# Hybrid layer: two gated FFNs, S5 scan and neighbourhood attention

A Trainium2 kernel in Tile, and a series of changes to it. Each change is traced through the code, then its result is given.

The kernel runs a first gated FFN over 1280 tokens, an S5 scan and attention as mixers, and a second gated FFN whose up projection uses seven block products. Weights stream mainly through three `ws` buffers and are split into a high and a low float32r half, so that `mm3` forms each product from three matmuls. Python generators in the queues `hi` and `bg` emit side work, such as `mods_rest`, `bias_prep` and `s5_prep`, whenever `pump` or `drain` advances them between matmul groups. Hidden activations go out to `hd1` and `hd` in DRAM and come back into rooms that `hid_need` and `hid_load` fill. Tracked semaphores order the engines, and tiles of one tag share its `bufs` slots in the order of their first writes.

## The inputs

The reference program's inputs, by name, type and shape:

~~~text
x: float32 [1, 1024, 1024]
c: float32 [1, 1024]
ctx: float32 [1, 256, 1024]
c_ctx: float32 [1024]
w_ada: float32 [1, 1024, 9216]
b_ada: float32 [1, 9216]
ln_g: float32 [1, 3, 1024]
ln_b: float32 [1, 3, 1024]
ffn1_w_up: float32 [1, 1024, 5632]
ffn1_w_down: float32 [1, 2816, 1024]
w_in: float32 [1, 1024, 2048]
na_rpb: float32 [1, 8, 15, 31]
s5_a_re: float32 [1, 2, 32, 64]
s5_a_im: float32 [1, 2, 32, 64]
s5_log_dt: float32 [1, 2, 32]
s5_b_re: float32 [1, 2, 32, 64, 16]
s5_b_im: float32 [1, 2, 32, 64, 16]
s5_c_re: float32 [1, 2, 32, 16, 64]
s5_c_im: float32 [1, 2, 32, 16, 64]
s5_d: float32 [1, 32, 16]
s5_w_glu: float32 [1, 512, 512]
s5_b_glu: float32 [1, 512]
w_out: float32 [1, 1024, 1024]
ffn2_w_up: float32 [1, 1024, 5632]
ffn2_w_down: float32 [1, 2816, 1024]
~~~

## The kernel

This version passes the check below. Parts that the changes do not touch are left out, as marked.

~~~python
import math
from contextlib import ExitStack
import numpy as np
import concourse.bass as bass
import concourse.tile as tile
from concourse import mybir
from concourse._compat import with_exitstack
from concourse.masks import make_identity
F32 = mybir.dt.float32
F32R = mybir.dt.float32r
I32 = mybir.dt.int32
AF = mybir.ActivationFunctionType
ALU = mybir.AluOpType
AX = mybir.AxisListType
PSUM = bass.MemoryType.PSUM
DRAM = bass.MemoryType.DRAM
D = 1024
KD = D // 128
T = 1024
TC = 256
FF = 2816
NF = FF // 128
ROWS = 16
COLS = 64
NH = 8
NG = 32
NCL = 128
NCC = 32
NPOS = NCC + NCL
NST = NPOS + NCC
ALPHA = 2.0 ** 0.25
EPS = 1e-6
NWS = 3
NB = 640
NHX = 2368
NLAT = 5
TAIL = 8
BIG = 1e30
S5W = 7 * 128 + 4 * NPOS
O_WF, O_WB, O_T, O_1F, O_2F, O_1B, O_2B = [i * 128 for i in range(7)]
O_C = 7 * 128
O_S = O_C + 2 * NPOS
@with_exitstack
def hybrid_layer(ctx: ExitStack, tc: tile.TileContext, I, out, dbg=None, stop=99):
# ... lines 45 to 47 left out
    V, S, G = nc.vector, nc.scalar, nc.gpsimd
    dq = nc.sync
    base = ctx.enter_context(tc.tile_pool(name="base", bufs=1))
    slot = ctx.enter_context(tc.tile_pool(name="slot", bufs=1))
    wp = ctx.enter_context(tc.tile_pool(name="wp", bufs=2))
    work = ctx.enter_context(tc.tile_pool(name="work", bufs=2))
    ps = ctx.enter_context(tc.tile_pool(name="ps", bufs=1, space=PSUM))
    dram = ctx.enter_context(tc.tile_pool(name="dram", bufs=1, space=DRAM))
    ctx.enter_context(tc.manual_schedule())
    cnt = [0]
    def nm(s):
        cnt[0] += 1
        return f"{s}_{cnt[0]}"
# ... lines 61 to 65 left out
    def bank(kind="m"):
        turn[kind] = turn.get(kind, -1) + 1
        i = banks[kind][turn[kind] % len(banks[kind])]
        return ps.tile([128, 512], F32, name=nm("pb"), tag=f"pb{i}")
    hi, bg, left = [], [], [0.0]
    def pump(us):
        left[0] = min(left[0], 0.0) + us
        for q in (hi, bg):
            for g in list(q):
# ... lines 75 to 83 left out
                if q is bg and q:
                    break
    def drain(*qs):
        for q in qs or (hi, bg):
            while q:
                try:
                    next(q[0])
                except StopIteration:
                    q.pop(0)
    def finish(g):
        while g in hi:
            try:
                next(hi[0])
            except StopIteration:
                hi.pop(0)
    def ztile():
        return work.tile([128, 1024], F32, name=nm("z"), tag="z", bufs=4)
    def half(tag):
        return work.tile([128, 512], F32, name=nm(tag), tag=tag, bufs=2)
    def rowt():
        return work.tile([128, 1024], F32, name=nm("row"), tag="row", bufs=3)
    def small(shape, tag, bufs=2):
        return work.tile(shape, F32, name=nm(tag), tag=tag, bufs=bufs)
    def slott(tag, shape, dt=F32):
        return slot.tile(shape, dt, name=nm(tag), tag=tag)
    def split(h, l, src):
        S.activation(h, src, AF.Copy)
        V.tensor_tensor(l, src, h.bitcast(F32), op=ALU.subtract)
    up1 = [I["wu1"][i] for i in range(2 * NF)]
    BACK = [f + j for f in range(NF - 2, -1, -2) for j in range(2)]
# ... lines 114 to 122 left out
    def item(us, f):
        for u in us:
            last_use[u] = len(items)
        items.append((max(us), f))
    def plain(aps):
        for ap in aps:
            u = len(units)
            units.append(ap)
            for j in range(2):
                item((u,), lambda u=u, j=j: wst[u][:, j * 512:(j + 1) * 512])
# ... lines 133 to 135 left out
        def s1():
            r = sums_of[ua] = rowt()
            V.tensor_tensor(r[:, 0:512], h(ug, 0), h(ug, 1), op=ALU.add)
            return r[:, 0:512]
        def s2():
            r = sums_of[ua][:, 512:1024]
            V.tensor_tensor(r, sums_of[ua][:, 0:512], h(ua, 0), op=ALU.subtract)
            return r
        def s3():
            r = sums_of[ua][:, 0:512]
            V.tensor_tensor(r, h(ug, 0), h(ua, 0), op=ALU.subtract)
            return r
        def s4():
            r = sums_of.pop(ua)[:, 512:1024]
            V.tensor_tensor(r, h(ua, 1), r, op=ALU.subtract)
            return r
        return {1: ((ua,), lambda: h(ua, 0)), 2: ((ua,), lambda: h(ua, 1)), 3: ((ua,), s4), 4: ((ug,), lambda: h(ug, 1)),
                5: ((ug,), s1), 6: ((ua,), s2), 7: ((ua, ug), s3)}
    ORDER = [(0, 1), (0, 2), (1, 1), (1, 2), (0, 5), (1, 5), (0, 6), (1, 6), (0, 4), (1, 4), (0, 7), (0, 3), (1, 7), (1, 3)]
    ORDER += [(f, i) for f in range(2, NF) for i in (1, 5, 6, 2, 7, 4, 3)]
    plain(up1 + up1[:2 * NLAT] + down(1, True) * 2 + col("wu", 4) + wv[:2] + col("wu", 4) + wv[2:] + wv)
    for i in range(4):
        plain([I["wq"][i], I["wk"][i]])
    plain(col("wg", 2) + col("wo", 8) * 2)
    U_ITEMS = WO_END = len(items)
    U2 = len(units)
    for f in range(NF):
        units += [I["wu2"][2 * f], I["wu2"][2 * f + 1]]
    sv = [seven(U2 + 2 * f) for f in range(NF)]
    for f, i in ORDER:
        item(*sv[f][i])
    DOWN = len(items)
    plain(col("wd2", NF) + down(2, False))
    def w_next(margin):
        u = pos[0]
        if u >= len(units) or (margin and u >= barred[0]):
            return False
        b = home[u][0] if u in home else turn_w[0] % NWS
        if b in owner and last_use[owner[b]] >= pos[1] - margin:
            assert margin, (u, b)
            return False
        if u in home:
            w = home[u][1]
        else:
            turn_w[0] += 1
            w = wp.tile([128, 1024], F32, name=nm("ws"), tag="ws", bufs=NWS)
# ... lines 182 to 186 left out
    def w_dma(n):
        while pos[0] < min(n, len(units)):
            assert w_next(0)
    ringed = set()
    ready = {}
    def source(i, need=True):
        if i not in ready and i < len(items):
            u, f = items[i]
            if not need and (u >= pos[0] or i < U_ITEMS or i >= DOWN):
                return
            w_dma(u + 1)
            ready[i] = f()
        return ready.get(i)
    def w_split(n, must):
        while pos[1] < min(n, len(items)):
            i = pos[1]
            if i not in apart and len(ringed) >= 4:
                assert i >= must, i
                break
            if items[i][0] >= barred[0] and i >= must:
                break
            src = source(i)
            if i in apart:
                wh, wl = apart.pop(i)
            else:
                ringed.add(i)
                wh = wp.tile([128, 512], F32R, name=nm("wh"), tag="wh", bufs=4)
                wl = wp.tile([128, 512], F32R, name=nm("wl"), tag="wl", bufs=4)
# ... lines 215 to 219 left out
    def take(n=1):
# ... lines 221 to 226 left out
        while w_next(2):
            pass
        return [wsp.pop(j) for j in range(i, i + n)]
    def dump(name, ap):
        if name in dbg:
            nc.sync.dma_start(dbg[name], ap)
    modl = base.tile([128, 9, KD], F32, name="modl")
    modc = base.tile([128, 5, KD], F32, name="modc")
    bada = base.tile([128, 9, KD], F32, name="bada")
    lnc = base.tile([128, 3, 2, KD], F32, name="lnc")
    xe = slott("XE", [128, 4, 1024])
    cb = I["c2"]
    def c_row(i):
        dq.dma_start(xe[:, i, :], bass.AP(tensor=cb.tensor, offset=cb.offset + i * D, ap=[[0, 128], [1, D]]))
        S.activation(xe[:, i, :], xe[:, i, :], AF.Silu)
# ... lines 242 to 244 left out
    def mod_load(m, k):
        w = mod_room[nload[0] % len(mod_room)]
        nload[0] += 1
        dq.dma_start(w, I["wada"][m * KD + k])
        return w
    xs, ws1 = [], []
    def x_load(k):
        x = ztile()
        dq.dma_start(x, I["xT"][k, :, 0:T])
        xs.append(x)
    def k_load(k):
        ws1.extend(mod_load(m, k) for m in range(2))
        x_load(k)
# ... lines 258 to 263 left out
    ident = base.tile([128, 128], F32, name="ident")
    make_identity(nc, ident)
    mhalf = base.tile([128, 1], F32, name="mhalf")
    G.memset(mhalf, -0.5)
    sgn = base.tile([128, 1], F32, name="sgn")
    V.memset(sgn[0:64], 1.0)
    V.memset(sgn[64:128], -1.0)
    scr = rowt()
    def mod_tile(w, m, k, lat, cx):
        for on, c, acc in ((lat, 0, modl), (cx, 1, modc)):
            if on:
                V.scalar_tensor_tensor(scr, w, 1.0, xe[:, c, :], op0=ALU.mult, op1=ALU.mult,
                                       accum_out=acc[:, m, k:k + 1])
    def mm3(p, wh, wl, xh, xl, first, last):
        mm(p, lhsT=wh, rhs=xh, start=first, stop=False)
        mm(p, lhsT=wh, rhs=xl, start=False, stop=False)
        mm(p, lhsT=wl, rhs=xh, start=False, stop=last)
    def by_feature(w, X, chunks, kind, after, tick=None):
        ps_ = []
        for c, (c0, n) in enumerate(chunks):
            p = bank(kind)[:, :n]
            for k in range(KD):
                wh, wl = w[k // 4]
                s = slice((k % 4) * 128, (k % 4 + 1) * 128)
                mm3(p, wh[:, s], wl[:, s], X[0][k][:, c0:c0 + n], X[1][k][:, c0:c0 + n], k == 0, k == KD - 1)
                if tick is not None and k % 2:
                    tick()
            after(c, p)
# ... lines 292 to 294 left out
    def flush():
        while sub:
            sub.pop(0)()
    def gate(a, g, h, l):
        t = half("hid")[:, :a.shape[-1]]
        S.activation(t, g, AF.Silu)
        V.tensor_tensor(t, a, t, op=ALU.mult)
        S.activation(h, t, AF.Copy)
        sub.append(lambda: V.tensor_tensor(l, t, h.bitcast(F32), op=ALU.subtract))
    def token_major(nf, nt, src, evac, us, tails=(2, 2), kinds="mm", beside=()):
        beside = iter(beside)
        for hf, tail in enumerate(tails):
            b = [bank(kinds[hf]) for _ in range(nt)]
            f = 0
            while f < nf:
                n = 1 if f < nf - tail else nf - f
                if n == 1 and tail > ahead[0] and nf - tail - f <= 4:
                    ahead[0] += 1
                ws = take(n)
# ... lines 314 to 328 left out
    def norm(affine=None):
        st = {}
        def half_done(t, hf, z):
            if hf == 0:
                st[t] = small([128, 2, 6], "st", 5)
            if hf == 1 and affine is not None:
                V.bn_stats(st[t][:, 1, :], z)
                affine(t, *stat(t))
            else:
                sub.append(lambda: V.bn_stats(st[t][:, hf, :], z))
        def stat(t):
            mv = small([128, 2], "mv", 5)
            V.bn_aggr(mv, st[t])
            rs = small([128, 1], "rs", 5)
            V.tensor_scalar(rs, mv[:, 1:2], EPS, None, op0=ALU.add)
            G.tensor_tensor(rs, rs, mhalf, op=ALU.pow)
            return mv, rs
        def rest(zs, done):
            mvs = []
            for t in range(len(zs)):
                mvs.append(stat(t))
                yield 0.3
            for t, (mv, rs) in enumerate(mvs):
                V.tensor_scalar(zs[t], zs[t], mv[:, 0:1], rs, op0=ALU.subtract, op1=ALU.mult)
                done(t, zs[t])
                yield 1.6
        return half_done, rest
    def transposed(zs, X, c0, g):
        n = len(zs) * 128
        for k0 in range(0, KD, 2):
            ks = (k0, k0 + 1)
            bs, xs = [bank("T")[:, :n] for _ in ks], [half("hid")[:, :n] for _ in ks]
# ... lines 361 to 379 left out
    def row_load(r, i, scale=None):
        src = I["lnr"]
        dq.dma_start(r, bass.AP(tensor=src.tensor, offset=src.offset + i * D, ap=[[0, 128], [1, D]]))
    xh1 = dram.tile([10, 128, 1024], F32, name="xh1")
    xh2 = dram.tile([8, 128, 1024], F32, name="xh2")
    def parts(p, q, m, n):
        size = p.shape[1] // n
        v = [p[:, i * n:(i + 1) * n] for i in range(min(size, 2 * m))]
        v += [q[:, i * n:(i + 1) * n] for i in range(2 * m - len(v))]
        return v[:m], v[m:]
    def x_block(m=KD, n=NB):
        return parts(slott("X", [128, 12 * NB], F32R), slott("XT", [128, 4 * NB], F32R), m, n)
    CH = ((0, 512), (512, 512), (1024, 256))
    NT = T + TC
    xa, xb_, xc = slott("X", [128, 12 * NB], F32R), slott("XT", [128, 4 * NB], F32R), slott("HA", [128, 16 * NB], F32R)
    xp = [t[:, i * NT:(i + 1) * NT] for t, n in ((xa, 6), (xb_, 2), (xc, 8)) for i in range(n)]
    X = xp[0::2], xp[1::2]
    hb0 = slott("HB", [128, 6 * NB], F32R)
# ... lines 398 to 403 left out
    def grow(k, units):
        for u in range(units):
            for kk in range(sofar[u], k + 1):
                wh, wl = wsp[2 * u + kk // 4]
                s = slice((kk % 4) * 128, (kk % 4 + 1) * 128)
                for p, (c0, n) in zip(pb8[u], CH):
                    mm3(p, wh[:, s], wl[:, s], X[0][kk][:, c0:c0 + n], X[1][kk][:, c0:c0 + n], kk == 0, kk == KD - 1)
            sofar[u] = k + 1
    rest_of = None
    for k in range(KD):
        if k + 2 < KD:
            k_load(k + 2)
        w_dma((2, 3, 4, 4, 4, 4, 5, 6)[k])
# ... lines 417 to 430 left out
        rest_of = lambda k=k, xt=xt: V.tensor_tensor(X[1][k][:, 0:T], xt, X[0][k][:, 0:T].bitcast(F32), op=ALU.subtract)
    rest_of()
    grow(KD - 1, 4)
    for i in range(8):
        wsp.pop(i)
    pos[2] = 8
    w_split(12, 0)
    started = ((pb8[0], pb8[1]), (pb8[2], pb8[3]))
    c_row(1)
    dq.dma_start(lnc, I["lnc"])
    bglu = base.tile([128, 4], F32, name="bglu")
    dq.dma_start(bglu, I["bglu"])
    gA = base.tile([128, 2, 2, KD], F32, name="gA")
    gB = base.tile([128, 2, KD], F32, name="gB")
    rows = {}
    def mods_rest():
        todo = [(m, k, lat, cx) for m, lat, cx in
                ((0, 0, 1), (1, 0, 1), (2, 1, 1), (3, 1, 1), (4, 1, 1), (5, 1, 0), (6, 1, 0), (7, 1, 0), (8, 1, 0))
                for k in range(KD)]
        mod_room[:] = mod_room[0:4]
        ws = [mod_load(*t[:2]) for t in todo[:4]]
        yield None
        for i, (m, k, lat, cx) in enumerate(todo):
            mod_tile(ws.pop(0), m, k, lat, cx)
            if i + 4 < len(todo):
                ws.append(mod_load(*todo[i + 4][:2]))
            yield 1.35 * (lat + cx)
            if m == 1 and k in (2, 3):
                zc.append(ztile().rearrange("p (k t) -> p k t", k=4))
                dq.dma_start(zc[-1], I["xT"][k * 4 - 8:k * 4 - 4, :, T:NT].rearrange("k p t -> p k t"))
            if (m, k) == (1, KD - 1):
                V.tensor_tensor(modc[:, 0:2, :], modc[:, 0:2, :], bada[:, 0:2, :], op=ALU.add)
                yield from x_ctx()
                ready_c.append(True)
            if (m, k) == (2, KD - 1):
                V.tensor_tensor(modl[:, 2, :], modl[:, 2, :], bada[:, 2, :], op=ALU.add)
                V.tensor_tensor(modc[:, 2, :], modc[:, 2, :], bada[:, 2, :], op=ALU.add)
                yield None
                rows["g2"] = row_from_cols(modl[:, 2, :], 0.5)
                rows["g2c"] = row_from_cols(modc[:, 2, :], 0.5)
        V.tensor_tensor(modl[:, 3:9, :], modl[:, 3:9, :], bada[:, 3:9, :], op=ALU.add)
        V.tensor_tensor(modc[:, 3:5, :], modc[:, 3:5, :], bada[:, 3:5, :], op=ALU.add)
        def affine(g, i, sh, sc):
            V.tensor_tensor(g[:, 0, :], lnc[:, i, 0, :], sc, op=ALU.mult)
            V.tensor_tensor(g[:, 1, :], lnc[:, i, 1, :], sc, op=ALU.mult)
            V.tensor_tensor(g[:, 1, :], g[:, 1, :], sh, op=ALU.add)
        affine(gA[:, 0], 0, modl[:, 3, :], modl[:, 4, :])
        affine(gA[:, 1], 0, modc[:, 3, :], modc[:, 4, :])
        affine(gB, 1, modl[:, 6, :], modl[:, 7, :])
        yield 2
    ready_c = []
    zc = []
    def x_ctx():
        for k in range(0, KD, 4):
            z4 = zc[k // 4]
            for i in range(4):
                j = k + i
                S.activation(z4[:, i], z4[:, i], AF.Identity, scale=modc[:, 1, j:j + 1], bias=modc[:, 0, j:j + 1])
                split(X[0][j][:, T:NT], X[1][j][:, T:NT], z4[:, i])
            yield 1.7
    hd1 = [dram.tile([128, 2, NT], F32, name=f"h1d{f}") for f in range(NF)]
    staged = [0]
    def gate_out(f, c, a, g):
        c0, n = CH[c]
        w = stage[staged[0] % len(stage)]
        staged[0] += 1
        h, l = w[:, 0:n], w[:, n:2 * n]
        gate(a, g, h, l)
        sub.append(lambda: G.dma_start(hd1[f][:, :, c0:c0 + n],
                                       w[:, 0:2 * n].bitcast(F32).rearrange("p (i t) -> p i t", i=2)))
    def up_first():
        lat, cx = ((0, CH[0]), (1, CH[1])), ((2, CH[2]),)
        def unit_pair(f, cs, us):
            ch = [c for _, c in cs]
            a = by_feature(take(2), X, ch, "m", lambda c, p: (pump(us), flush()))
            by_feature(take(2), X, ch, "m", lambda c, p: (pump(us), flush(), gate_out(f, cs[c][0], a[c], p)))
        for f, (a, g) in enumerate(started):
            for c in range(2):
                flush()
                gate_out(f, c, a[c], g[c])
        for f in range(len(started), NF):
            if f == NLAT:
                while not ready_c:
                    next(bg[0])
            unit_pair(f, lat if f < NLAT else lat + cx, 3.5)
        hid_need(0, 2)
        for f in range(NLAT):
            unit_pair(f, cx, 0.8)
        flush()
    def ln1_done(t0):
        def f(t, z):
            dq.dma_start(xh1[t0 + t], z)
            dump(f"xh1_{t0 + t}", z)
        return f
    s5m = dram.tile([NG, 128, S5W], F32, name="s5m")
    e5 = dram.tile([NG, 16, 240], F32, name="e5")
    r8 = base.tile([128, 2, NG], F32, name="r8")
    def s5_prep():
        AR, AI, EC, ES, BE = 0, 9, 18, 26, 34
        xe2 = slott("XE", [128, 4096])
        par = xe2[:, 0:2304].rearrange("p (d g c) -> p d g c", d=2, g=NG)
        V.memset(xe2[:, 0:2304], 0.0)
        def pv(c, n=1):
            return par[:, :, :, c:c + n].rearrange("p d g c -> p c (d g)")
        T0, T1 = rowt(), xe2[:, 2304:4096]
        zt = T0
        zi = [0]
        def t64(n=1):
            zi[0] += n
            return zt[:, (zi[0] - n) * 64:zi[0] * 64]
        def tt(o, a, b, op):
            V.tensor_tensor(o, a, b, op=op)
        def ts(o, a, c1, op1, c2=None, op2=None):
            if op2 is None:
                V.tensor_scalar(o, a, c1, None, op0=op1)
            else:
                V.tensor_scalar(o, a, c1, c2, op0=op1, op1=op2)
# ... lines 548 to 552 left out
        MAG = 1.5 * 2.0 ** 23
# ... lines 554 to 671 left out
        def coeffs(n):
            t = small([128, 4, 4, 16], "cbt")
            dq.dma_start(t, I["s5c"][:, n % 2, n // 2 * 4:n // 2 * 4 + 4])
            return t
        c8 = ztile().rearrange("p (i x k) -> p i x k", i=2, k=8)
        V.memset(c8[:, 0, :, 0:1], 1.0)
        V.memset(c8[:, 1, :, 0:1], 0.0)
# ... lines 679 to 695 left out
        for it in range(16):
# ... lines 697 to 702 left out
            def pc(c, sh):
                return pb[:, :, c:c + 1].to_broadcast(sh)
# ... lines 705 to 707 left out
            def pw(c, js, n):
                return pb[:, :, c:c + 9][:, :, js, None].to_broadcast([128, 4, n, 16])
            def cw(t, n):
                return t[:, :, None, :].to_broadcast([128, 4, n, 16])
            def sgn_mul(o, a, b):
                V.scalar_tensor_tensor(o, a, sgn, b, op0=ALU.mult, op1=ALU.mult)
            def temp():
                return bank("q")[:, 0:512].rearrange("p (g j c) -> p g j c", g=4, j=8)
# ... lines 716 to 747 left out
            def pwb(c):
                return pb[:, :, c:c + 8][:, :, jb, None].to_broadcast([128, 4, 8, 16])
# ... lines 750 to 758 left out
            C = zD.rearrange("p (g k) -> p g k", g=4)
# ... lines 760 to 782 left out
            def rest(b=b, d=d, kt=kt, dst=dst, C=C, Sn=Sn, zC=zC):
# ... lines 784 to 790 left out
                E = small([128, 15, 16], "E5", 1)
# ... lines 792 to 804 left out
    rp = dram.tile([NH, 31, 31], F32, name="rp")
    ur = dram.tile([NH, ROWS, 31, 16], F32, name="ur")
    ub = dram.tile([2, NH, ROWS, 496], F32, name="ub")
    bd = dram.tile([NH, 8, ROWS, 880], F32, name="bd")
    def bias_prep():
        yield None
        yield None
        z = ztile()
        V.memset(z[0:NH, :], 0.0)
        z3 = z[0:NH, 0:961].rearrange("p (c r) -> p c r", c=31)[:, :, 8:23]
# ... lines 815 to 821 left out
        for r in range(ROWS):
            dq.dma_start(ur[:, r], rp[:, :, 15 - r:31 - r])
            if r % 4 == 3:
                yield None
        u = ztile()
        dq.dma_start(u[:, 0:496], ur.rearrange("h r c k -> (h r) (c k)"))
        for _ in range(8):
# ... lines 829 to 839 left out
    if stop == 0:
        bg += [mods_rest(), bias_prep(), s5_prep()]
        drain()
        dump("s5m", s5m)
        dump("ub", ub.rearrange("v h r x -> v (h r) x"))
        dump("r8", r8)
        return
    bg += [mods_rest(), s5_prep()]
    hi.append(bias_prep())
    def rows_in(zs, src, n):
        for t in range(n):
            zs.append(slott(f"A{t}", [128, 1024]))
            dq.dma_start(zs[t], src[t])
            yield None
    xms = []
    def rows_x(t0, ts):
        zs = [ztile() for t in ts]
        for t, z in zip(ts, zs):
            dq.dma_start(z, xh1[t])
        yield None
        yield None
        yield from transposed(zs, xms[0], ts[0] * 128, gA[:, 0])
    def xm_a():
        xms.append(x_block())
        yield from rows_x(0, range(3))
        yield from rows_x(3, range(3, 5))
    tiles_of = lambda t, n: [t[:, i * NT:(i + 1) * NT] for i in range(n)]
    hb1 = slott("HB", [128, 6 * NB], F32R)
    rB, rX, rT, rA = tiles_of(hb1, 3), tiles_of(xa, 6), tiles_of(xb_, 2), tiles_of(xc, 8)
    steps = [(b, f) for b in range(2) for f in list(range(NF)) + BACK]
    rooms, nrooms = [], []
    rooms.append(dict(enumerate(rB + rX + rT + rA + rB)))
    rooms[0].update({("again", f): r for f, r in zip((2, 0, 1), (rT[1], rX[5], rT[0]))})
    r11 = [rB[1], rB[2], rA[7], rB[0], rA[5], rA[6], rA[3], rA[4], rA[1], rA[2], rA[0]]
    rooms.append({f: r11[f % 11] for f in range(NF)})
    late = [f for f in BACK if f < 11]
    rooms[1].update({("again", f): rooms[1][g] for f, g in zip(late, [f for f in BACK if f >= 11])})
    loads, held = [], {}
    for n, (b, f) in enumerate(steps):
        if held.get(id(rooms[b][f])) == (b, f) and (b, f) not in [l[1] for l in loads if l[4]]:
            loads[[l[1] for l in loads].index((b, f))][3] = n
            continue
        if ("again", f) in rooms[b] and n >= 2 * NF * b + NF:
            r = rooms[b][("again", f)]
            loads.append([n, (b, f), r, n, True])
# ... lines 885 to 889 left out
    for n, key in enumerate(steps):
        where[n] = [l[2] for l in loads if l[1] == key and l[0] <= n][-1]
    last_of = []
    for i, l in enumerate(loads):
        last_of.append(max([m[3] for m in loads[:i] if m[2] is l[2]], default=-1))
    issued = [0]
    def hid_need(n, ahead_by):
        while issued[0] < len(loads):
            need, (b, f), r = loads[issued[0]][:3]
            if need > n + ahead_by or last_of[issued[0]] >= n:
                assert need > n
                return
            dq.dma_start(r.bitcast(F32).rearrange("p (i t) -> p i t", i=2), hd1[f][:, :, b * NB:(b + 1) * NB])
            issued[0] += 1
    up_first()
    zs = []
    hi.append(rows_in(zs, I["xt"], 5))
    step_n, where_now = [-1], {}
    for b in range(2):
        if b == 1:
            zs = zn
            drain(bg)
            hi.append(xm_a())
        half_done, rest = norm()
        half_, seen = [0], set()
        def hidden1(i, t):
            f = BACK[i] if half_[0] else i
            if (half_[0], f) not in seen:
                seen.add((half_[0], f))
                step_n[0] += 1
                hid_need(step_n[0], 9)
                where_now[f] = where[step_n[0]]
            v = where_now[f].rearrange("p (i t) -> p i t", i=2)
            return [v[:, j, t * 128:(t + 1) * 128] for j in range(2)]
        def evac(hf, t, p):
            z = zs[t][:, hf * 512:(hf + 1) * 512]
            g = rows["g2c" if b == 1 and t >= 3 else "g2"]
            V.tensor_tensor(p, p, g[:, hf * 512:(hf + 1) * 512], op=ALU.mult)
            V.scalar_tensor_tensor(z, z, ALPHA, p, op0=ALU.mult, op1=ALU.add)
            half_done(t, hf, z)
            if t == 4:
                half_[0] = 1 - hf
        token_major(NF, 5, hidden1, evac, 2.4)
        hi.append(rest(zs, ln1_done(5 * b)))
        if b == 0:
            zn = []
            hi.append(rows_in(zn, I["xt"][5:10], 5))
    drain(bg)
    if stop == 1:
        drain()
        return
    MIX = ((0, 384), (384, 256))
    xms.append(parts(slott("HA", [128, 16 * NB], F32R), None, KD, NB))
    def xm_b():
        yield from transposed(zs[0:3], xms[1], 0, gA[:, 0])
        yield from transposed(zs[3:5], xms[1], 384, gA[:, 1])
    hi.append(xm_b())
    usd = dram.tile([4, 128, 8, NST], F32, name="usd")
# ... lines 948 to 950 left out
    def u_proj(b):
        for ct in range(4):
            o = us4[ct][:, :, NCC:NPOS].rearrange("p s (r c) -> p c s r", c=8)
            def ev(c, p):
                if b == 1 and c == 1:
                    i = p.rearrange("p (k s) -> p s k", s=8)
                    S.activation(us4[ct][:, :, 0:NCC], i, AF.Copy)
# ... lines 958 to 966 left out
    qd = dram.tile([4, 2, 128, T], F32, name="qd")
    kd = dram.tile([4, 2, 128, T + TC], F32, name="kd")
    vd = dram.tile([10, 128, 512], F32, name="vd")
    def fill():
        for b in range(2):
            ps_ = [bank("f") for _ in range(5)]
            for k in range(KD):
                wh, wl = take(1)[0]
                for t in range(5):
# ... lines 976 to 978 left out
                    mm(ps_[t], lhsT=h, rhs=wl, start=False, stop=False)
                    mm(ps_[t], lhsT=l, rhs=wh, start=False, stop=k == KD - 1)
                if k < KD - 1:
                    yield
            for t in range(0, 5, 2):
# ... lines 984 to 990 left out
        for ct in range(4):
            for dst, sc in ((qd, -0.125), (kd, 1.0)):
                w = take(2)
                for b in range(2):
                    for c, (c0, n) in enumerate(MIX):
                        if dst is qd and b == 1 and c == 1:
                            continue
                        def ev(_, p):
# ... lines 999 to 1008 left out
    for _ in range(done):
        next(fills)
        pump(3.2)
    drain()
    u_proj(1)
    GS = [slott(f"A{t}", [128, 1024]) for t in range(4)]
# ... lines 1015 to 1020 left out
    def s5_load(g):
        dq.dma_start(mats[g % 3], s5m[g])
        ct, gi = divmod(g, 8)
        dq.dma_start(uts[g % 4], bass.AP(tensor=usv.tensor, offset=usv.offset + (ct * 128 + gi * 16) * 8 * NST,
                                         ap=[[NST, 8], [8 * NST, 16], [1, NST]]))
    def s5_in(g):
        M, ut = mats[g % 3], uts[g % 4]
        x = xb[g] = bank("x")
        mm(x[:, 0:NPOS], lhsT=M[:, O_WF:O_WF + 128], rhs=ut[:, 0:NPOS], start=True, stop=True)
        mm(x[:, NPOS:2 * NPOS], lhsT=M[:, O_WB:O_WB + 128], rhs=ut[:, NST - NPOS:NST][:, ::-1],
           start=True, stop=True)
    def s5_scan(g):
        M, x = mats[g % 3], xb[g][:, 0:2 * NPOS]
        C, Sn = M[:, O_C:O_C + 2 * NPOS], M[:, O_S:O_S + 2 * NPOS]
        z = ztile()
        a, b, h = [z[:, i * 320:(i + 1) * 320] for i in range(3)]
        V.tensor_tensor(a, x, C, op=ALU.mult)
# ... lines 1038 to 1073 left out
    for g in range(NG):
        if g % 8 == 0:
            ysb = ztile().rearrange("p (t c) -> p t c", t=8)
        ab = s5_scan(g)
        while done < begun + (nfill - begun) * (g + 1) // NG:
# ... lines 1079 to 1090 left out
    def g_split(ct):
        split(gh[ct], gl[ct], GS[ct])
# ... lines 1093 to 1096 left out
    for _ in fills:
        pass
    g_split(3)
    if stop == 2:
# ... lines 1101 to 1111 left out
    TK = T + TC
# ... lines 1113 to 1157 left out
    A = {}
    def scores(n):
# ... lines 1160 to 1167 left out
        for o, sl in ((lambda i: pw[i], ks), (lambda i: pc[:, i * TC:(i + 1) * TC], slice(T, T + TC))):
            for i in range(2):
                q, kh, kl = heads[hp][i]
                mm(o(i), lhsT=q[:, qs], rhs=kh[:, sl], start=True, stop=False)
                mm(o(i), lhsT=q[:, qs], rhs=kl[:, sl], start=False, stop=True)
        zs = [ztile() for _ in range(2)]
        A[n] = dict(hp=hp, j=j, nk=nk, st=st, zs=zs, pc=pc, kt=c0 // 8)
        for i in range(2):
# ... lines 1176 to 1185 left out
    def sums(n):
        st = A[n]["st"]
        V.tensor_tensor(st[:, 8:10], st[:, 4:6], st[:, 6:8], op=ALU.add)
        V.reciprocal(st[:, 10:12], st[:, 8:10])
# ... lines 1190 to 1218 left out
    def take_o(n):
        a = A[n]
        a["y"] = small([128, 256], "cbt")[:, 0:128]
        for i in range(2):
            S.activation(a["y"][:, i * 64:(i + 1) * 64], ob[:, n % 2 * 128 + i * 64:n % 2 * 128 + (i + 1) * 64],
                         AF.Copy, scale=a["st"][:, 10 + i:11 + i])
    def turn_o(n):
        nc.tensor.transpose(oy[:, 0:128], A[n]["y"], ident)
    def take_y(n):
        a = A[n]
        tk = slice(a["j"] * 128, (a["j"] + 1) * 128)
        S.activation(yn[0][a["hp"]][:, tk], oy[:, 0:128], AF.Copy)
    def take_l(n):
        a = A.pop(n)
        tk = slice(a["j"] * 128, (a["j"] + 1) * 128)
        V.tensor_tensor(yn[1][a["hp"]][:, tk], oy[:, 0:128],
                        yn[0][a["hp"]][:, tk].bitcast(F32), op=ALU.subtract)
    NA = 32
    def on(f, n):
        if 0 <= n < NA:
            f(n)
    ysh = [(hb[:, f * T:(f + 1) * T] if f < 3 else ha[:, 8 * T:9 * T]).bitcast(F32R) for f in range(4)]
    ysl, zz = [], {}
    def resid(ts):
        for t in ts:
            o = {0: me[:, 0:1024], 1: zx[:, 0:1024], 2: zx[:, 1024:2048], 4: me[:, 2048:3072], 5: me[:, 3072:4096]}
            zz[t] = o[t] if t in o else ztile()
            dq.dma_start(zz[t], xh1[t])
        yield None
# ... lines 1248 to 1279 left out
    for n in range(NA):
        if n % 8 == 2 and n // 8 < 3:
            heads[n // 8 + 1] = pair_load(n // 8 + 1)
        if n % 8 == 3 and n // 8 < 3:
            sides[n // 8 + 1] = side_load(n // 8 + 1)
        if n == 24:
# ... lines 1286 to 1291 left out
    def last_steps():
        for n in range(NA, NA + 5):
            step(n)
            yield
        rows["g5"] = row_from_cols(modl[:, 5, :], 1.0, "y")
        hi.append(resid((4, 5, 6, 7)))
        yield
    if stop == 3:
        list(last_steps())
        drain()
        if dbg:
            for i in range(2):
# ... lines 1304 to 1311 left out
    BL = (b1[0:4] + b1[8:12], b1[4:8] + b1[12:16])
# ... lines 1313 to 1315 left out
    xf = dram.tile([4, 128, 1024], F32, name="xf")
    hd = [dram.tile([128, 2048], F32, name=f"hd{f}") for f in range(NF)]
# ... lines 1318 to 1339 left out
    def more_units():
        finish(left1)
        hx = slott("HX", [128, NHX])
        uw.extend([hx[:, 0:1024], hx[:, 1024:2048]])
        for u in range(U2, U2 + 2 * NF):
            if (u - U2) % 5 < 2:
                home[u] = (f"hx{(u - U2) % 5}", uw[(u - U2) % 5])
# ... lines 1347 to 1350 left out
    def normed(t, mv, rs):
        def go():
            z = zz[4 + t]
            V.tensor_scalar(z, z, mv[:, 0:1], rs, op0=ALU.subtract, op1=ALU.mult)
            dq.dma_start(xh2[4 + t], z)
        scaled.append(go)
    for b in range(2):
        def src(f, t):
            s = slice((4 * b + t) * 128, (4 * b + t + 1) * 128)
            return (ysh[f][:, s], ysl[f][:, s]) if f < 4 else (yn[0][f - 4][:, s], yn[1][f - 4][:, s])
        half_done, rest = norm(normed if b else None)
        def evac(hf_, t, p):
# ... lines 1363 to 1368 left out
            half_done(t, hf_, z)
            if b and hf_ == 0 and t == 3:
                more_units()
        if b:
# ... lines 1373 to 1375 left out
        if b == 0:
# ... lines 1377 to 1379 left out
            hi.append(left1)
    drain()
    ahead[0] = 4
    ht = slott("HB", [128, 6 * NB])
# ... lines 1384 to 1394 left out
    RB = {1: (BL[0][0:4], BL[1][0:4]), 2: (BL[0][4:8], BL[1][4:8]), 5: pair(hp[0:8]),
          3: pair(hp[8:16]), 6: pair(hp[16:20] + ap_[0:4]), 4: pair(ap_[4:8] + spare)}
    zr = [zz[t] for t in range(4, 8)]
    def turned_z(k):
        b = bank("h")
        for t, x in enumerate(zr):
            nc.tensor.transpose(b[:, t * 128:(t + 1) * 128], x[:, k * 128:(k + 1) * 128], ident)
        return b
    def right1(ks):
        bs = [turned_z(k) for k in ks]
        for k, b in zip(ks, bs):
            V.scalar_tensor_tensor(t1f[k], b, gB[:, 0, k:k + 1], x11[k], op0=ALU.mult, op1=ALU.subtract)
        for k in ks:
            split(RB[5][0][k], RB[5][1][k], t1f[k])
# ... lines 1409 to 1416 left out
    def right3():
        for k in range(4):
            V.tensor_tensor(x21[k], x21[k], t1f[k], op=ALU.subtract)
        for k in range(4):
            split(RB[4][0][k], RB[4][1][k], x21[k])
# ... lines 1422 to 1431 left out
    def prod(p, w, X):
        wh, wl = w
        for k in range(4):
            s = slice(k * 128, (k + 1) * 128)
            mm3(p, wh[:, s], wl[:, s], X[0][k], X[1][k], k == 0, k == 3)
    later2 = []
    def settle():
        now, later2[:] = list(later2), []
        for g in now:
            try:
                next(g)
                later2.append(g)
            except StopIteration:
                pass
    def gated(f):
        s = st2.pop(f)
        zA, zB = s["A"], s["B"]
        V.tensor_tensor(zA, zA, zB, op=ALU.mult)
        o = hring[f % 2]
        S.activation(o[:, 0:1024].bitcast(F32R), zA, AF.Copy)
        yield
        V.tensor_tensor(o[:, 1024:2048].bitcast(F32R), zA, o[:, 0:1024], op=ALU.subtract)
        yield
        G.dma_start(hd[f], o)
    bfree = [4, 5, 0, 1, 2, 3]
    def take_bank(s, i):
        n = bfree.pop(0)
        s[i] = ps.tile([128, 512], F32, name=nm("pb"), tag=f"pb{n}"), n
    def add(o, s, i, x, done=True):
        V.tensor_tensor(o, s[i][0], x, op=ALU.add)
        if done:
            bfree.append(s.pop(i)[1])
    def product(f, i):
        settle()
        w = take()[0]
        s = st2.setdefault(f, {})
        take_bank(s, i)
        prod(s[i][0], w, RB[i])
        if i == 1:
            s["A"] = ztile()
            S.activation(s["A"][:, 0:512], s[1][0], AF.Copy)
            bfree.append(s.pop(1)[1])
        if i == 7:
            s["B"] = ztile()
        A, B = s.get("A"), s.get("B")
        lo, hi_ = slice(0, 512), slice(512, 1024)
        if i == 6:
            add(A[:, hi_], s, 6, A[:, lo])
            s["u2"] = True
        if i in (2, 6) and 2 in s and "u2" in s:
            add(A[:, lo], s, 2, A[:, lo])
        if i == 7:
            add(B[:, hi_], s, 7, A[:, hi_])
            add(A[:, hi_], s, 5, A[:, hi_], False)
            s["u3"] = True
        if i in (4, 7) and 4 in s and "u3" in s:
            add(B[:, lo], s, 4, B[:, hi_])
            add(B[:, hi_], s, 5, B[:, hi_])
# ... lines 1490 to 1506 left out
    def room_add(t, lo, hi_):
        hid_room.extend(t[:, i * 1024:(i + 1) * 1024] for i in range(lo, hi_))
# ... lines 1509 to 1511 left out
    def hid_load(b, f):
        if f < len(hid_room):
            t = hid_room[f]
            hid2[f] = t.rearrange("p (i t) -> p i t", i=2)
            dq.dma_start(hid2[f].bitcast(F32), hd[f].rearrange("p (i t) -> p i t", i=2)[:, :, b * 512:(b + 1) * 512])
    nprod = 0
    for f, i in ORDER:
        product(f, i)
        nprod += 1
        ramp(nprod)
        if f == NF - 1:
            if i == 2:
                for j in range(4):
# ... lines 1525 to 1541 left out
    for i in range(5):
        apart[len(items) - 5 + i] = free[i][:, 0:512], free[i][:, 512:1024]
        if i < 4:
            apart[DOWN + 2 * NF - 4 + i] = apart[len(items) - 5 + i]
    def resid2(zs):
        for z in zs:
            V.tensor_tensor(z, z, rows["g1"], op=ALU.mult)
            yield 1.2
            V.tensor_tensor(z, z, rows["b1"], op=ALU.add)
            yield 1.2
    def setup2():
# ... lines 1553 to 1557 left out
        for b in range(2):
            for t in range(4):
                z = ztile() if b == 0 else slott(f"A{t}", [128, 1024])
                dq.dma_start(z, xh2[4 * b + t])
                z2.append(z)
# ... lines 1563 to 1570 left out
    def updated(b, t, hf, p):
        c = slice(hf * 512, (hf + 1) * 512)
        z = z2[4 * b + t][:, c]
        V.tensor_tensor(p, p, rows["g8"][:, c], op=ALU.mult)
        V.scalar_tensor_tensor(z, z, ALPHA, p, op0=ALU.mult, op1=ALU.add)
        return z
    def ln3_done(t, z):
        V.tensor_tensor(z, z, fin[0], op=ALU.mult)
        V.tensor_tensor(z, z, fin[1], op=ALU.add)
        dq.dma_start(out[t], z)
    half_done, rest = norm()
    acc = [[bank("d") for _ in range(2)] for _ in range(4)]
    LAST = 2
    for f in range(NF - LAST + 1):
        n = 1 if f < NF - LAST else LAST
        if f == NF - LAST - 1:
            ahead[0] = 8
        ws = take(2 * n)
        for t in range(4):
            for i in range(n):
                h, l = hidden(f + i, t)
                for hf in range(2):
                    wh, wl = ws[2 * i + hf]
                    mm(acc[t][hf], lhsT=h, rhs=wh, start=f + i == 0, stop=False)
                    mm(acc[t][hf], lhsT=h, rhs=wl, start=False, stop=False)
                    mm(acc[t][hf], lhsT=l, rhs=wh, start=False, stop=f + i == NF - 1)
            if n > 1:
                for hf in range(2):
                    half_done(t, hf, updated(0, t, hf, acc[t][hf]))
        if f + 6 < NF:
            hid_load(0, f + 6)
        if 5 <= f:
# ... lines 1603 to 1615 left out
    def follow():
        for f in range(NF - LAST - 4, NF):
            hid_load(1, f)
            yield
    token_major(NF, 4, hidden, lambda hf, t, p: half_done(t, hf, updated(1, t, hf, p)), 2.0, (2, TAIL), "dd", follow())
    drain()
def layout(inp):
    a = {k: np.asarray(v) for k, v in inp.items()}
    asc = np.ascontiguousarray
    r = {}
    x = a["x"][0]
    perm = (np.arange(ROWS)[None, :] * COLS + np.arange(COLS)[:, None]).reshape(-1)
    xp = x[perm]
    both = np.concatenate([xp, a["ctx"][0]], 0)
    r["xT"] = asc(both.T.reshape(KD, 128, T + TC))
    r["xt"] = asc(both.reshape(10, 128, D))
    r["c2"] = asc(np.stack([a["c"][0], a["c_ctx"]]))
    r["wada"] = asc(a["w_ada"][0].T.reshape(72, 128, D))
    r["bada"] = asc(a["b_ada"][0].reshape(9, KD, 128).transpose(2, 0, 1))
    lgb = np.stack([a["ln_g"][0], a["ln_b"][0]], 1)
    r["lnc"] = asc(lgb.reshape(3, 2, KD, 128).transpose(3, 0, 1, 2))
    r["lnr"] = asc(lgb.reshape(6, D))
    for i in (1, 2):
        w = a[f"ffn{i}_w_up"][0].reshape(KD, 128, 2, NF, 128)
        r[f"wu{i}"] = asc(w.transpose(3, 2, 1, 0, 4).reshape(2 * NF, 128, 1024))
        r[f"wd{i}"] = asc(a[f"ffn{i}_w_down"][0].reshape(NF, 128, 1024))
    w = a["w_in"][0].reshape(KD, 128, 4, 4, 128).transpose(2, 3, 1, 0, 4).reshape(4, 4, 128, 1024)
    r["wq"], r["wk"], r["wu"] = asc(w[0]), asc(w[1]), asc(w[3])
    r["wv"] = asc(a["w_in"][0][:, 1024:1536].reshape(4, 2, 128, 512).transpose(0, 2, 1, 3).reshape(4, 128, 1024))
    w = np.roll(a["w_out"][0], 512, 0)
    r["wo"] = asc(w.reshape(4, 2, 128, 2, 512).transpose(3, 0, 2, 1, 4).reshape(8, 128, 1024))
    w = a["s5_w_glu"][0].reshape(4, 128, 2, 2, 128)
    r["wg"] = asc(w.transpose(2, 1, 3, 0, 4).reshape(2, 128, 1024))
    r["bglu"] = asc(a["s5_b_glu"][0].reshape(4, 128).T)
    r["rpbT"] = asc(a["na_rpb"][0].transpose(0, 2, 1))
    q, k = np.arange(ROWS), np.arange(ROWS)
    r0 = np.clip(q - 4, 0, 8)
    rowm = np.where((k[None] >= r0[:, None]) & (k[None] < r0[:, None] + 8), 0.0, BIG)
    c = np.arange(31)
    colm = np.where((c >= 7) & (c <= 22), 0.0, BIG)
    r["mask"] = asc(np.concatenate([np.tile(rowm, (NH, 1)), np.tile(colm, (128, 1))], 1).astype(np.float32))
    r["eye"] = asc((np.arange(128)[:, None] % 32 == np.arange(16)[None]).astype(np.float32))
    dc = np.zeros((8, 4, 32), np.float32)
    dc[:, :, :16] = a["s5_d"][0].reshape(8, 4, 16)
    r["dcol"] = asc(dc.reshape(8, 128).T)
    def dup(x):
        x = x.reshape(64, 64).T
        return np.concatenate([x, x], 0)
    r["s5p"] = asc(np.concatenate([dup(a["s5_a_re"][0]), dup(a["s5_a_im"][0]),
                                   dup(np.repeat(a["s5_log_dt"][0][:, :, None], 64, 2))], 1))
    cr, ci = [a[f"s5_c_{n}"][0].transpose(3, 0, 1, 2) for n in ("re", "im")]
    br, bi = [a[f"s5_b_{n}"][0].transpose(2, 0, 1, 3) for n in ("re", "im")]
    r["s5c"] = asc(np.stack([np.concatenate([cr, ci]), np.concatenate([ci, cr]),
                             np.concatenate([br, bi]), np.concatenate([bi, br])], 3))
    return r
def kernel(**inputs):
# ... lines 1672 to 1676 left out
    I = {n: nc.dram_tensor(n, v.shape, mybir.dt.from_np(v.dtype), kind="ExternalInput").ap()
         for n, v in arrays.items()}
    out = nc.dram_tensor("out", (8, 128, D), F32, kind="ExternalOutput").ap()
    with _tile.TileContext(nc) as tc:
        hybrid_layer(tc, I, out)
    r = _run(nc, [arrays], core_ids=[0])
    got = r.results[0]["out"].reshape(COLS, ROWS, D).transpose(1, 0, 2)
    return np.ascontiguousarray(got.reshape(1, T, D))
~~~

## The check

Each version is built for the chip and then run in the instruction-level simulator with its race detector on. The run must end, and the outputs must be finite and agree with the reference within bounds. A version can fail by a data race (a PSUM bank conflict among them), a semaphore race, a deadlock, NaN or inf, wrong values, a read of memory that it has not written, or a refusal by the build. The simulator fills memory that was never written with NaN and refuses most reads of bytes that still belong to an earlier tile. Tile gives a tile its slot at its first write; tiles of one tag take their slots in the order in which the code first writes them, while other ready work may be reordered; a deadlock over slots is found when the kernel is built.

## Change 1, to the kernel above

~~~diff
--- before.py
+++ after.py
@@ -1452,7 +1452,7 @@
         yield
         V.tensor_tensor(o[:, 1024:2048].bitcast(F32R), zA, o[:, 0:1024], op=ALU.subtract)
         yield
-        G.dma_start(hd[f], o)
+        dq.dma_start(hd[f], o)
     bfree = [4, 5, 0, 1, 2, 3]
     def take_bank(s, i):
         n = bfree.pop(0)
@@ -1638,7 +1638,9 @@
     for i in (1, 2):
         w = a[f"ffn{i}_w_up"][0].reshape(KD, 128, 2, NF, 128)
         r[f"wu{i}"] = asc(w.transpose(3, 2, 1, 0, 4).reshape(2 * NF, 128, 1024))
-        r[f"wd{i}"] = asc(a[f"ffn{i}_w_down"][0].reshape(NF, 128, 1024))
+        w = a[f"ffn{i}_w_down"][0].reshape(2, NF // 2, 128, 2, 512).transpose(0, 3, 1, 2, 4)
+        r[f"wd{i}"] = asc(w.reshape(NF, 2, 128, 512).transpose(0, 2, 1, 3).reshape(NF, 128, 1024))
+    r["wd2"] = asc(a["ffn2_w_down"][0].reshape(NF, 128, 1024))
     w = a["w_in"][0].reshape(KD, 128, 4, 4, 128).transpose(2, 3, 1, 0, 4).reshape(4, 4, 128, 1024)
     r["wq"], r["wk"], r["wu"] = asc(w[0]), asc(w[1]), asc(w[3])
     r["wv"] = asc(a["w_in"][0][:, 1024:1536].reshape(4, 2, 128, 512).transpose(0, 2, 1, 3).reshape(4, 128, 1024))
~~~

The change issues the `hd[f]` store in `gated` from `dq` instead of `G`, and packs `wd1` in `layout` by row half and column half, leaving `wd2` as it was. Two things are to be checked: whether the units from `down(1, True)` give `token_major` the `wd1` rows and columns each step needs, and whether `dq` issues each `hd[f]` store without holding back a load its wait depends on.

`r["wd1"]` used to hold W rows 128f to 128f+127 at `wd1[f]`, that is 44 blocks of 128×512 indexed by row block f and column half. The new reshape puts at block n = 2u+j the row half n//22, the column half n%22//11 and the row block n%11 inside that half. Only n = 0, 21, 22 and 43 keep their content. `wd1[0][:, 512:1024]` now holds row block 1, columns 0:512, where row block 0, columns 512:1024, stood.

`down(1, True) * 2` and `token_major` are untouched by the diff and are right for the old places, so 40 of 44 blocks reach the wrong hidden step or column half. `wd2` is reassigned and stays right.

In `gated` the store follows the S copy and the V subtract. The Trainium skill's page "DMA: Bandwidth & Descriptors" puts a DMA's wait on the issuing sequencer. Here that wait needs products whose weights `take` returned earlier in the code, so the store holds back no load that it needs. `evac` still adds finite but wrong FFN1 sums to the residual, and the output has wrong values.

Verdict: it gives wrong values.

Result: the version gave wrong values.

~~~text
output 0 (1, 1024, 1024): relative error 8.609e-02 (under 2e-2 is asked for); farthest at (0, 924, 207): -0.3150821328163147 for 0.8505641222000122
~~~

## Change 2, to the kernel above

This one passes the check and is taken as given; some later changes start from it.

~~~diff
--- before.py
+++ after.py
@@ -449,15 +449,15 @@
                 for k in range(KD)]
         mod_room[:] = mod_room[0:4]
         ws = [mod_load(*t[:2]) for t in todo[:4]]
+        for k in range(0, KD, 4):
+            zc.append(ztile().rearrange("p (k t) -> p k t", k=4))
+            dq.dma_start(zc[-1], I["xT"][k:k + 4, :, T:NT].rearrange("k p t -> p k t"))
         yield None
         for i, (m, k, lat, cx) in enumerate(todo):
             mod_tile(ws.pop(0), m, k, lat, cx)
             if i + 4 < len(todo):
                 ws.append(mod_load(*todo[i + 4][:2]))
             yield 1.35 * (lat + cx)
-            if m == 1 and k in (2, 3):
-                zc.append(ztile().rearrange("p (k t) -> p k t", k=4))
-                dq.dma_start(zc[-1], I["xT"][k * 4 - 8:k * 4 - 4, :, T:NT].rearrange("k p t -> p k t"))
             if (m, k) == (1, KD - 1):
                 V.tensor_tensor(modc[:, 0:2, :], modc[:, 0:2, :], bada[:, 0:2, :], op=ALU.add)
                 yield from x_ctx()
@@ -482,7 +482,9 @@
     zc = []
     def x_ctx():
         for k in range(0, KD, 4):
-            z4 = zc[k // 4]
+            z4 = ztile().rearrange("p (k t) -> p k t", k=4)
+            dq.dma_start(z4, I["xT"][k:k + 4, :, T:NT].rearrange("k p t -> p k t"))
+            yield None
             for i in range(4):
                 j = k + i
                 S.activation(z4[:, i], z4[:, i], AF.Identity, scale=modc[:, 1, j:j + 1], bias=modc[:, 0, j:j + 1])
@@ -512,7 +514,7 @@
             if f == NLAT:
                 while not ready_c:
                     next(bg[0])
-            unit_pair(f, lat if f < NLAT else lat + cx, 3.5)
+            unit_pair(f, lat if f < NLAT else lat + cx, 3.2)
         hid_need(0, 2)
         for f in range(NLAT):
             unit_pair(f, cx, 0.8)
@@ -908,7 +910,6 @@
     for b in range(2):
         if b == 1:
             zs = zn
-            drain(bg)
             hi.append(xm_a())
         half_done, rest = norm()
         half_, seen = [0], set()
@@ -1452,7 +1453,7 @@
         yield
         V.tensor_tensor(o[:, 1024:2048].bitcast(F32R), zA, o[:, 0:1024], op=ALU.subtract)
         yield
-        G.dma_start(hd[f], o)
+        dq.dma_start(hd[f], o)
     bfree = [4, 5, 0, 1, 2, 3]
     def take_bank(s, i):
         n = bfree.pop(0)
~~~

## Change 3, on top of change 2

~~~diff
--- before.py
+++ after.py
@@ -482,9 +482,7 @@
     zc = []
     def x_ctx():
         for k in range(0, KD, 4):
-            z4 = ztile().rearrange("p (k t) -> p k t", k=4)
-            dq.dma_start(z4, I["xT"][k:k + 4, :, T:NT].rearrange("k p t -> p k t"))
-            yield None
+            z4 = zc[k // 4]
             for i in range(4):
                 j = k + i
                 S.activation(z4[:, i], z4[:, i], AF.Identity, scale=modc[:, 1, j:j + 1], bias=modc[:, 0, j:j + 1])
@@ -910,6 +908,7 @@
     for b in range(2):
         if b == 1:
             zs = zn
+            drain(bg)
             hi.append(xm_a())
         half_done, rest = norm()
         half_, seen = [0], set()
@@ -918,7 +917,7 @@
             if (half_[0], f) not in seen:
                 seen.add((half_[0], f))
                 step_n[0] += 1
-                hid_need(step_n[0], 9)
+                hid_need(step_n[0], 2)
                 where_now[f] = where[step_n[0]]
             v = where_now[f].rearrange("p (i t) -> p i t", i=2)
             return [v[:, j, t * 128:(t + 1) * 128] for j in range(2)]
@@ -1453,7 +1452,7 @@
         yield
         V.tensor_tensor(o[:, 1024:2048].bitcast(F32R), zA, o[:, 0:1024], op=ALU.subtract)
         yield
-        dq.dma_start(hd[f], o)
+        G.dma_start(hd[f], o)
     bfree = [4, 5, 0, 1, 2, 3]
     def take_bank(s, i):
         n = bfree.pop(0)
~~~

The change makes `x_ctx` read the `zc` tiles loaded as `mods_rest` starts, restores `drain(bg)` before `xm_a`, lowers `ahead_by` in `hidden1` to 2, and stores `hd[f]` from `G`. Two things are to be checked: whether `z` tiles taken while `zc` is held until `x_ctx` can all get slots, and whether `hid_need` issues each step's load before `hidden1` reads its room.

The `z` tag has `bufs=4`. The first advance of `mods_rest` writes two `zc` tiles; `bias_prep` takes `z` and `u`, which makes four. `x_ctx` waits for `modc`: `mod_load` fills `mod_room` and `mod_tile` writes `scr` of tag `row`, so releasing `zc` needs no further `z` tile. `x_ctx` runs inside `mods_rest`, and `s5_prep` stands behind that generator in `bg`. `drain(bg)` exhausts `bg` before `hi.append(xm_a())`, so every `z` access of `s5_prep` precedes the three and two tiles of `rows_x` in the code, and none of them waits on a later tile.

`hid_need(n, 2)` returns early only when `need > n + 2`, or when the room's earlier load is used at step n or later. In both cases `assert need > n` must hold. It does: the passing version, with a lead of 9, had issued each load due at step n by then, so its `last_of` is below n and the lead of 2 issues it by step n too. For example, f = 19 shares `rB[0]` with f = 0, last used at step 0; its load comes within reach at step 17 and is read at step 19. `hidden1` calls `hid_need` before it takes `where[step_n[0]]`. The smaller lead only shortens the prefetch.

Verdict: it passes the check.

Result: the version passed the check.

## Change 4, to the kernel above

~~~diff
--- before.py
+++ after.py
@@ -512,7 +512,7 @@
             if f == NLAT:
                 while not ready_c:
                     next(bg[0])
-            unit_pair(f, lat if f < NLAT else lat + cx, 3.5)
+            unit_pair(f, lat if f < NLAT else lat + cx, 3.2)
         hid_need(0, 2)
         for f in range(NLAT):
             unit_pair(f, cx, 0.8)
~~~

The change lowers the time that `up_first` passes to `pump` in its main loop from 3.5 to 3.2, so the queued generators advance at a different pace. Two things are to be checked: whether `mods_rest` has set `rows["g2"]` before `evac` first reads it, and whether the `z` tiles of `zc`, `bias_prep` and `s5_prep` can all obtain slots in the resulting write order.

`mods_rest` is `bg[0]`. At `f == NLAT` the loop `while not ready_c` makes sure that it is through m = 0, m = 1 and `x_ctx`. From there to `rows["g2"]` it yields 8 × 2.7 = 21.6 and one `None`. The units f = 5 to 21 call `pump` 17 × 2 × 3 = 102 times, worth 326.4 at 3.2, and the five context units add 10 × 0.8 = 8. The printed yields of `bias_prep`, ahead in `hi`, are `None` and name no time. `evac` runs only in `token_major`, after `up_first()` returns, so both rows exist by then.

The `z` tag has four slots. `zc` takes two, at m = 1 and k = 2, 3, and `x_ctx` consumes them in the same generator; `bias_prep` takes `z` and `u`. The four fit together in whichever order the pace writes them. `s5_prep` stands second in `bg` and takes its tiles when `mods_rest` has ended. `gate` uses `hid`, and the FFN1 rows use the `A` slots. `drain(bg)` still precedes `xm_a`, so all `z` accesses of `s5_prep` come before those of `rows_x`, and no tile waits on a later one.

Verdict: it passes the check.

Result: the version passed the check.

## Change 5, on top of change 2

~~~diff
--- before.py
+++ after.py
@@ -515,7 +515,6 @@
                 while not ready_c:
                     next(bg[0])
             unit_pair(f, lat if f < NLAT else lat + cx, 3.2)
-        hid_need(0, 2)
         for f in range(NLAT):
             unit_pair(f, cx, 0.8)
         flush()
@@ -1453,7 +1452,7 @@
         yield
         V.tensor_tensor(o[:, 1024:2048].bitcast(F32R), zA, o[:, 0:1024], op=ALU.subtract)
         yield
-        dq.dma_start(hd[f], o)
+        G.dma_start(hd[f], o)
     bfree = [4, 5, 0, 1, 2, 3]
     def take_bank(s, i):
         n = bfree.pop(0)
~~~

The change removes the `hid_need(0, 2)` call from `up_first`, so the first loads from `hd1` are issued in `hidden1`, and issues the `hd[f]` store from `G` instead of `dq`. Two things are to be checked: whether `hid_need` at step 0 issues every load that `where` names before it is read, and whether `hb1` takes the `HB` slot only after the last use of `hb0`.

`step_n` starts at -1, so the first `hidden1` call sets it to 0 and calls `hid_need(0, 9)` with `issued[0]` at 0. The rooms for steps 0 to 9 are three of `rB`, six of `rX` and `rT[0]`. Each is the first load of its room, so `last_of` is -1, and all ten loads are issued. Only then does `where_now[f] = where[step_n[0]]` name `rB[0]`. The loads read `hd1[f][:, :, 0:640]`, and every `gate_out` store precedes them, since `up_first` ends with `flush()`. Tracked semaphores hold each load for its store and each matmul for its load.

`HB` has one slot. `hb0` is created first, and `hb1` takes the slot at its first write, the load into `rB[0]`. That write stood at the removed line, before the five `unit_pair(f, cx, 0.8)` calls, and now stands after them. Moving it later leaves every use of `hb0` that preceded it still in front.

`hid_need` contains no `pump` and no `yield`, so the generators of the passing version it starts from keep their pace. On `G` the `hd[f]` store waits for the same S and V writes of `o`.

Verdict: it passes the check.

Result: the version passed the check.
